# A change to a kernel

A Trainium2 kernel in raw Bass. Each change is traced through the code before it is run; then its result is given, and at the end why.

## The inputs

From the reference program:

~~~python
D_MODEL = 1024
BATCH = 1
SEQ = 256
DEPTH = 2
N_MEM = 256
EPS = 1e-6
ATTN_HEADS = 8
ATTN_KV_HEADS = 2
ATTN_REP = ATTN_HEADS // ATTN_KV_HEADS
ATTN_HEAD_DIM = 64
ATTN_WIDTH = ATTN_HEADS * ATTN_HEAD_DIM
ATTN_KV_WIDTH = ATTN_KV_HEADS * ATTN_HEAD_DIM
WINDOW = 128
ATTN_BLOCK = 128
S5_WIDTH = 512
S5_GROUP = 16
S5_GROUPS = S5_WIDTH // S5_GROUP
S5_STATE = 64
S5_DT_MIN = 0.001
S5_DT_MAX = 0.1
SSD_INNER = D_MODEL
SSD_HEAD_DIM = 64
SSD_HEADS = SSD_INNER // SSD_HEAD_DIM
SSD_GROUPS = 2
SSD_STATE = 64
SSD_CONV = 4
SSD_CHUNK = 128
SSD_CONV_DIM = SSD_INNER + 2 * SSD_GROUPS * SSD_STATE
N_BRANCH = 3
IN_COLS = ATTN_WIDTH + 2 * ATTN_KV_WIDTH + S5_WIDTH + SSD_INNER + SSD_CONV_DIM + SSD_HEADS + N_BRANCH * D_MODEL
XA_HEADS = 4
XA_HEAD_DIM = 64
XA_WIDTH = XA_HEADS * XA_HEAD_DIM
PEER_HEADS = 8
PEER_KEY_DIM = 256
PEER_N_KEYS = 128
PEER_N_EXPERTS = PEER_N_KEYS * PEER_N_KEYS
PEER_TOPK = 16
PEER_TOKEN_BLOCK = 128
~~~

The reference program's inputs, by name, type and shape:

~~~text
x: float32 [1, 256, 1024]
mem: float32 [1, 256, 1024]
norm_mix: float32 [2, 1024]
w_in: float32 [2, 1024, 6672]
attn_sinks: float32 [2, 8]
s5_lambda_re: float32 [2, 32, 64]
s5_lambda_im: float32 [2, 32, 64]
s5_log_dt: float32 [2, 32]
s5_b_re: float32 [2, 32, 64, 16]
s5_b_im: float32 [2, 32, 64, 16]
s5_c_re: float32 [2, 32, 16, 64]
s5_c_im: float32 [2, 32, 16, 64]
s5_d: float32 [2, 512]
s5_glu_a: float32 [2, 512, 1024]
s5_glu_b: float32 [2, 512, 1024]
ssd_conv_w: float32 [2, 4, 1280]
ssd_conv_b: float32 [2, 1280]
ssd_dt_bias: float32 [2, 16]
ssd_a_log: float32 [2, 16]
ssd_d: float32 [2, 16]
ssd_norm: float32 [2, 1024]
w_attn_out: float32 [2, 512, 1024]
w_ssd_out: float32 [2, 1024, 1024]
w_o: float32 [2, 1024, 1024]
norm_xattn: float32 [2, 1024]
norm_mem: float32 [2, 1024]
xa_wq: float32 [2, 1024, 256]
xa_wkv: float32 [2, 1024, 512]
xa_wo: float32 [2, 256, 1024]
norm_ffn: float32 [2, 1024]
peer_wq: float32 [2, 1024, 2048]
peer_k1: float32 [2, 128, 128]
peer_k2: float32 [2, 128, 128]
peer_u: float32 [2, 16384, 1024]
peer_v: float32 [2, 16384, 1024]
norm_final: float32 [1024]
~~~

## The kernel

This version passes the check below. Parts that the changes do not touch are left out, as marked.

~~~python
from contextlib import ExitStack
import math
import numpy as np
import concourse.bass as bass
from concourse import mybir
from concourse.alu_op_type import AluOpType as ALU
F32, F32R, U32, I32 = mybir.dt.float32, mybir.dt.float32r, mybir.dt.uint32, mybir.dt.int32
ACT = mybir.ActivationFunctionType
AX = mybir.AxisListType
P = 128
D = 1024
SEQ = 256
TT = SEQ // P
KT = D // P
HALF = 512
EPS = 1e-6
HEADS, KVH, REP, HD = 8, 2, 4, 64
# ... lines 18 to 21 left out
EXPERTS = NKEYS * NKEYS
MAGIC = 12582912.0
TWO_PI = 6.283185
# ... lines 25 to 37 stand in the diff
_at = 0
for _name, _n in (("lr", 16), ("li", 16), ("ldt", 16), ("bre", 256), ("bim", 256), ("cre", 256), ("cim", 256),
                  ("s5d", 4), ("convw", 40), ("convb", 10), ("g_mix", 8), ("g_x", 8), ("g_mem", 8), ("g_ssd", 8),
                  ("dtb", 16), ("alog", 16), ("ssdd", 16), ("sinks", 8), ("wdt", 128), ("k1", 128), ("k2", 128)):
# ... lines 42 to 50 left out
SLOTS = 8
ROW = 2 * D
class Signal:
    def __init__(self, sem, per, pre=0):
        self.sem, self.per, self.pre = sem, per, pre
    def at(self, layer, k):
        return layer * self.per + (k + self.pre)
def build(nc, depth, x_d, mem_d, units_d, wq_d, par_d, const_d, gffn_d, gfin_d, table_d, memT_d, out_d):
    ctx = ExitStack()
    with ctx:
        def sb(name, shape, dt=F32):
            return ctx.enter_context(nc.sbuf_tensor(name, shape, dt))
        def sig(name, per, pre=0):
            return Signal(ctx.enter_context(nc.semaphore(name)), per, pre)
# ... lines 65 to 73 left out
        arena = sb("arena", [P, SLOTS * ROW])
        gates = sb("gates", [P, 16 * SEQ])
        zs = sb("zs", [P, TT, D])
        uT = sb("uT", [P, 4, SEQ])
# ... lines 78 to 80 left out
        def cst(name):
            return const[:, CCOLS[name][0]:CCOLS[name][1]]
        def pr(name):
            return par[:, COLS[name][0]:COLS[name][1]]
        def cut(t, start, *shape):
            n = int(np.prod(shape))
            v = t[:, start:start + n]
            if len(shape) == 2:
                v = v.rearrange("p (a b) -> p a b", b=shape[1])
            if len(shape) == 3:
                v = v.rearrange("p (a b c) -> p a b c", b=shape[1], c=shape[2])
            return v
        ident, later, upto = cst("ident"), cst("later"), cst("upto")
        sc0, sc1 = cut(gates, 0, HEADS, P), cut(gates, 1024, HEADS, 2 * P)
# ... lines 95 to 101 stand in the diff
        xbcT, xbcC = cut(arena, 2304, 10, SEQ + 3), cut(arena, 13824, 10, SEQ)
        bb = cut(arena, 15136, 3, 256)
        S5N = 4 * SEQ
        rot_r, rot_i, tmp1, tmp2 = (cut(arena, 4896 + i * S5N, 4, SEQ) for i in range(4))
        sn, cs = [cut(arena, 8992 + i * S5N, 4, SEQ) for i in (0, 2)], [cut(arena, 8992 + i * S5N, 4, SEQ) for i in (1, 3)]
# ... lines 107 to 134 left out
        mx, nmx, sums, sinkd, esink = tiny(2, 8), tiny(2, 8), tiny(2, 8), tiny(2, 8), tiny(2, 8)
# ... lines 136 to 143 left out
        layer_base = tiny(1)
# ... lines 145 to 153 left out
        eid = sb("eid", [P, 16])
        idx_next = sb("idx_next", [P, TT, 16], U32)
        idx = sb("idx", [P, TT, 16], U32)
        psum = ctx.enter_context(nc.psum_tensor("psum", [P, 8, HALF], F32))
        PJ, M = [psum[:, i, :] for i in range(2)], [psum[:, i, :] for i in range(2, 8)]
# ... lines 159 to 161 left out
        par_in = sig("par_in", 16)
        gnat_in = sig("gnat_in", 16)
        unit_in = [sig(f"unit_in{r}", 16 * UNITS // RING) for r in range(RING)]
        wq_in = sig("wq_in", 16 * PH)
        row_in = [sig(f"row_in{s}", 16 * PH * TT * TOPK // SLOTS) for s in range(SLOTS)]
        out_done = sig("out_done", 0)
        ms_ready, root_ready = sig("ms_ready", 4, 1), sig("root_ready", 4, 1)
# ... lines 169 to 176 stand in the diff
        memT_in, hm_ready, wdt_ready = sig("memT_in", 16), sig("hm_ready", 1, 1), sig("wdt_ready", 1)
# ... lines 178 to 184 stand in the diff
        ys5_pre, ys5_gelu, ys5_ready = sig("ys5_pre", 4), sig("ys5_gelu", 1), sig("ys5_ready", 1)
        conv_ready, silu_ready = sig("conv_ready", 2), sig("silu_ready", 2)
# ... lines 187 to 212 left out
        def _(sp):
            sp.dma_start(par[:, :], par_d[0]).then_inc(par_in.sem, 16)
# ... lines 215 to 221 left out
            sp.dma_start(memT_d.rearrange("p (k t) -> p k t", k=KT), memT0).then_inc(memT_out.sem, 16)
            with sp.Fori(0, depth) as L:
                for n in range(UNITS):
                    sp.wait_ge(lo_ready.sem, lo_ready.at(L, n + 1))
                    sp.dma_start(ring[:, n % RING, :], units_d[L * UNITS + (n + RING)]).then_inc(
                        unit_in[n % RING].sem, 16)
                    if n == U_SSD:
                        sp.wait_ge(xn_ready.sem, xn_ready.at(L, 4))
# ... lines 230 to 237 left out
                sp.dma_start(memT, memT_d.rearrange("p (k t) -> p k t", k=KT)).then_inc(memT_in.sem, 16)
                sp.wait_ge(sk_full.sem, sk_full.at(L, PH))
                sp.dma_start(par[:, :], par_d[L + 1]).then_inc(par_in.sem, 16)
            sp.wait_ge(hn_ready.sem, depth)
            sp.dma_start(gnat, gfin_d.partition_broadcast(P)).then_inc(gnat_in.sem, 16)
            sp.wait_ge(xn_ready.sem, xn_ready.at(depth, 2))
# ... lines 244 to 247 left out
            sp.wait_ge(par_in.sem, 16 * (depth + 1))
        @block.gpsimd
        def _(pool):
# ... lines 251 to 262 left out
            def into_tiles(dst, src, scale):
                for g in range(2):
                    last = nc.gpsimd.tensor_scalar(
                        dst[64 * g:64 * g + 64, :, 16 * g:16 * g + 16],
                        src.rearrange("p (j i) -> p j i", i=16)[64 * g:64 * g + 64, :, :], scale, 0.0, ALU.mult, ALU.add)
                return last
            with pool.Fori(0, depth) as L:
                def weights_lo(n0, n1):
                    for n in range(n0, n1):
                        pool.wait_ge(hi_ready.sem, hi_ready.at(L, n + 1))
                        nc.gpsimd.tensor_tensor(w_lo[:, n % RING, :], ring[:, n % RING, :],
# ... lines 274 to 296 stand in the diff
        @block.tensor
        def _(pe):
# ... lines 299 to 303 left out
            def transposes(xn_at, full):
                for tt in range(TT):
                    pe.wait_ge(xn_ready.sem, xn_at(tt + 1))
# ... lines 307 to 311 left out
            def at(s, k):
                return s.at(0, k)
            def unit(n):
                pe.wait_ge(lo_ready.sem, at(lo_ready, n + 1))
                return w_hi[:, n % RING, :], w_lo[:, n % RING, :]
            def job(j):
# ... lines 318 to 323 stand in the diff
            ALLP = slice(None)
            def tile_T(out, w, i, kts, src, k0=0):
                for kt in range(kts):
                    q = (i * kts + kt) * P
                    m = product(out, both(w, ALLP, slice(q, q + P)), both(src, ALLP, k0 + kt, ALLP),
                                kt == 0, kt == kts - 1)
                return m
            def columns_T(j, n, src):
                out = job(j)
                for i in range(2):
                    tile_T(out[:, i * SEQ:(i + 1) * SEQ], unit(n + i), 0, KT, src).then_inc(unit_used.sem, 1)
            def narrow_T(j, n, k0):
# ... lines 336 to 338 left out
                m.then_inc(unit_used.sem, 1)
            def rows_N(banks, n, units, kts, cols, src):
                for v in range(units):
                    w = unit(n + v)
                    for tt in range(TT):
                        for k in range(kts):
                            m = product(banks[tt], both(src, ALLP, kts * v + k, slice(tt * P, (tt + 1) * P)),
                                        both(w, ALLP, slice(k * cols, (k + 1) * cols)),
                                        v == 0 and k == 0, v == units - 1 and k == kts - 1)
                    m.then_inc(unit_used.sem, 1)
# ... lines 349 to 351 left out
            def memory_values():
                out, halves = job(J_XV), (unit(U_XV), unit(U_XV + 1))
                for tt in range(TT):
                    for kt in range(KT):
# ... lines 356 to 358 left out
                        if tt == TT - 1 and kt % 4 == 3:
                            m.then_inc(unit_used.sem, 1)
# ... lines 361 to 395 left out
            with pe.Fori(0, depth) as L:
                at = lambda s, k: s.at(L, k)
# ... lines 398 to 424 stand in the diff
                    t.then_inc(zT_full.sem, 1)
# ... lines 426 to 431 stand in the diff
                        for b in range(4):
                            r = slice(32 * b, 32 * b + 32)
                            m = nc.tensor.matmul(M[b][:, part * SEQ:(part + 1) * SEQ], Zflat[part][r, c * P:(c + 1) * P],
                                                 uT[r, c, :], start=True, stop=True)
# ... lines 436 to 441 stand in the diff
                        for b in range(4):
                            m = nc.tensor.matmul(M[4 + c % 2][32 * b:32 * b + 32, 0:SEQ], mat[:, 4 * c + b, :],
# ... lines 444 to 461 stand in the diff
                for G in range(KVH):
                    for j in range(REP):
                        t = nc.tensor.transpose(M[2 + G][:, j * P:(j + 1) * P], sc0[:, 4 * G + j, :], ident)
# ... lines 465 to 478 left out
                pe.wait_ge(p_ready.sem, p_ready.at(L, 2))
                for kb in range(TT):
                    for G in range(KVH):
                        for j in range(REP):
# ... lines 483 to 488 stand in the diff
                    for kb in range(TT):
# ... lines 490 to 497 stand in the diff
                        for i in range(4):
                            t = nc.tensor.transpose(M[2 * c + half][:, i * P:(i + 1) * P],
# ... lines 500 to 563 left out
                pe.wait_ge(hT_ready.sem, hT_ready.at(L, 8))
                for i in range(4):
                    columns_T(J_SSD + i, U_SSD + 2 * i, hT)
                pe.wait_ge(merged_ready.sem, merged_ready.at(L, 1))
                for c in range(2):
                    rows_N([job(J_WO + 2 * c), job(J_WO + 2 * c + 1)], U_WO + 4 * c, 4, 2, HALF, bT)
# ... lines 570 to 576 stand in the diff
                        m = nc.tensor.matmul(M[2 * tt + h % 2][:, (h // 2) * SEQ:(h // 2 + 1) * SEQ],
                                             qxT[r, h // 2, tt * P:(tt + 1) * P], kxT[r, h // 2, :], start=True, stop=True)
                    m.then_inc(sx_full.sem, 1)
# ... lines 580 to 602 left out
                pe.wait_ge(hT_ready.sem, hT_ready.at(L, 16))
# ... lines 604 to 610 left out
        def _(act):
            A = nc.scalar.activation
            def norm_root(need, done):
                act.wait_ge(ms_ready.sem, need)
                A(root, ms, ACT.Sqrt).then_inc(root_ready.sem, 1)
# ... lines 616 to 626 left out
            def memory_hi(n, at):
                act.wait_ge(unit_in[n].sem, at(unit_in[n], 16))
                A(w_hi[:, n, :], ring[:, n, :], ACT.Copy).then_inc(hi_ready.sem, 1)
            def memory_out(j, at):
# ... lines 631 to 644 stand in the diff
            with act.Fori(0, depth) as L:
                made = [RING]
                def weights_hi(upto):
                    for n in range(made[0], min(upto, UNITS)):
                        act.wait_ge(unit_in[n % RING].sem, unit_in[n % RING].at(L, 16 * (n // RING + 1)))
                        if n >= RING:
                            act.wait_ge(unit_used.sem, unit_used.at(L, n - RING + 1))
                        A(w_hi[:, n % RING, :], ring[:, n % RING, :], ACT.Copy).then_inc(hi_ready.sem, 1)
                        made[0] = n + 1
                def evac(j, out, func=ACT.Copy, **kw):
                    weights_hi(UNITS_OF_JOB[j] + 3)
                    act.wait_ge(unit_used.sem, unit_used.at(L, UNITS_OF_JOB[j]))
# ... lines 657 to 665 stand in the diff
                    for b in range(4):
                        A(phi[:, b, :], cst("time"), ACT.Copy, scale=th2pi[:, 4 * c + b:4 * c + b + 1])
                    act.drain()
                    A(turn, phi, ACT.Copy, bias=MAGIC).then_inc(phi_ready.sem, 1)
                def trig(c):
                    act.wait_ge(frac_ready.sem, frac_ready.at(L, c + 1))
                    if c >= 2:
                        act.wait_ge(state_ready.sem, state_ready.at(L, c - 1))
# ... lines 674 to 707 stand in the diff
                A(b_hi[:, 4:8, :], uT[:, :, :], ACT.Gelu_apprx_tanh)
                act.drain()
                A(uT[:, :, :], uT[:, :, :], ACT.Gelu_apprx_tanh).then_inc(ys5_gelu.sem, 1)
                evac(J_Z + 2, zs[:, 0, HALF:D], ACT.Silu)
                evac(J_Z + 3, zs[:, 1, HALF:D], ACT.Silu)
                for G in range(2):
                    act.wait_ge(pT_full.sem, pT_full.at(L, G + 1))
                    A(pT0[:, G * HALF:(G + 1) * HALF], M[2 + G][:, :], ACT.Copy).then_inc(pT_ready.sem, 1)
                act.wait_ge(dt_arg.sem, dt_arg.at(L, 1))
                A(sp_e, sp_a, ACT.Exp, scale=-1.0)
                A(nega, pr("alog"), ACT.Exp).then_inc(dt_exp.sem, 1)
                act.wait_ge(dt_one.sem, dt_one.at(L, 1))
                A(sp_l, sp_d, ACT.Ln).then_inc(dt_log.sem, 1)
                for q in range(4):
                    act.wait_ge(pT_full.sem, pT_full.at(L, 3 + q))
                    A(pT1[:, q // 2, (q % 2) * HALF:(q % 2 + 1) * HALF], M[q][:, :], ACT.Copy).then_inc(pT_ready.sem, 1)
# ... lines 724 to 729 left out
                for c in range(2):
                    for half in range(2):
                        act.wait_ge(xs_full.sem, xs_full.at(L, 2 * c + half + 1))
                        A(xsn[:, c, half * HALF:(half + 1) * HALF], M[2 * c + half][:, :], ACT.Copy).then_inc(xs_ready.sem, 1)
# ... lines 734 to 750 left out
                A(s0, M[0][:, :], ACT.Copy).then_inc(s0_ready.sem, 1)
                weights_hi(UNITS_OF_JOB[J_ATTN + 1] + 3)
                decays(1)
                for n in range(4):
                    freed = proj_free[(J_ATTN + n) % 2]
                    act.wait_ge(freed.sem, freed.at(L, (J_ATTN + n) // 2 + 1))
# ... lines 757 to 768 left out
                for tt in range(TT):
                    act.wait_ge(mxx_ready.sem, mxx_ready.at(L, tt + 1))
                    for h in range(XH):
                        A(scx[:, tt, h, :], M[2 * tt + h // 2][:, (h % 2) * SEQ:(h % 2 + 1) * SEQ], ACT.Exp,
                          scale=HD ** -0.5, bias=mxx[:, tt, h:h + 1], accum_out=sumx[:, tt, h:h + 1])
                    A(small[:, 799:800], small[:, 799:800], ACT.Copy).then_inc(expx_ready.sem, 1)
                    act.drain()
                for tt in range(TT):
                    for kb in range(TT):
                        act.wait_ge(pTx_full.sem, pTx_full.at(L, 2 * tt + kb + 1))
                        A(pTx[:, tt, :, :].rearrange("p h k -> p (h k)")[:, kb * HALF:(kb + 1) * HALF],
                          M[(4, 0)[tt] + kb][:, :], ACT.Copy).then_inc(pTx_ready.sem, 1)
                assert made[0] == UNITS
                def peer_hi(h):
                    act.wait_ge(wq_in.sem, wq_in.at(L, h * 16 + 16))
                    A(w_hi[:, 0:2, :], wq, ACT.Copy).then_inc(wq_hi.sem, 1)
                def peer_out(h):
                    act.wait_ge(qh_full.sem, qh_full.at(L, h + 1))
                    A(qh, PJ[0][:, :].rearrange("p (a t) -> p a t", a=2), ACT.Copy).then_inc(qh_ready.sem, 1)
                    act.wait_ge(sk_full.sem, sk_full.at(L, h + 1))
                    A(sk, PJ[1][:, :].rearrange("p (r k) -> p r k", r=4), ACT.Copy).then_inc(sk_ready.sem, 1)
                def peer_exp(h, tt):
                    act.wait_ge(top_ready.sem, top_ready.at(L, h * TT + (tt + 1)))
                    A(gnext[:, tt, :], gnext[:, tt, :], ACT.Exp, accum_out=psum16[:, tt:tt + 1])
                    A(small[:, 799:800], small[:, 799:800], ACT.Copy).then_inc(topexp_ready.sem, 1)
# ... lines 794 to 824 left out
                act.wait_ge(unit_used.sem, unit_used.at(L, U_XO))
# ... lines 826 to 839 left out
        def _(dve):
            V = nc.vector
            TS, TTn, STT = V.tensor_scalar, V.tensor_tensor, V.scalar_tensor_tensor
            def bc(ap, axis, shape):
                return ap.unsqueeze(axis).to_broadcast(shape)
            def norm_sums(src):
# ... lines 846 to 849 left out
                TS(ms, ssq, 1.0 / D, EPS, ALU.mult, ALU.add).then_inc(ms_ready.sem, 1)
            def norm_rows(src, root_at, gain=None):
# ... lines 852 to 854 left out
                for tt in range(TT):
                    if gain is None:
                        TS(xn[:, tt, :], src[:, tt, :], rstd[:, tt:tt + 1], None, ALU.mult).then_inc(xn_ready.sem, 1)
                    else:
                        i = STT(xn[:, tt, :], src[:, tt, :], rstd[:, tt:tt + 1], gain, ALU.mult, ALU.mult)
                        i.then_inc(xn_ready.sem, 1)
# ... lines 861 to 867 left out
            def norm_T(full_at, gain, tiles=range(TT), hi=h_hi, lo=h_lo):
                for tt in tiles:
                    for half in range(2):
# ... lines 871 to 882 left out
                        i.then_inc(hT_ready.sem, 1)
# ... lines 884 to 902 left out
            def memory_lo(n, at):
                dve.wait_ge(hi_ready.sem, at(hi_ready, n + 1))
                TTn(w_lo[:, n, :], ring[:, n, :], w_hi[:, n, :].bitcast(F32), ALU.subtract).then_inc(lo_ready.sem, 1)
            def s5_small():
                exp_exact(dts5, pr("ldt"))
                TTn(la, pr("lr"), dts5, ALU.mult)
                TTn(th, pr("li"), dts5, ALU.mult)
                dve.drain()
                TS(th2pi, th, 1.0 / (2 * math.pi), None, ALU.mult)
                dve.drain()
                TS(t16a, th2pi, MAGIC, MAGIC, ALU.add, ALU.subtract)
                dve.drain()
                TTn(ang, th2pi, t16a, ALU.subtract).then_inc(s5_arg.sem, 1)
                exp_exact(mag, la)
            V.memset(layer_base, 0.0)
            V.memset(small[:, 798:800], 0.0)
            dve.wait_ge(par_in.sem, 16)
            dve.wait_ge(mem_in.sem, 16)
            norm(memN, 1)
# ... lines 922 to 930 stand in the diff
                for half in range(2):
                    r = 2 * tt + half
                    V.max(topv[:, r, 0:8], sk[:, r, :])
# ... lines 934 to 947 left out
            def routing_pairs(h, tt):
# ... lines 949 to 961 left out
                TS(gnext[:, tt, :], ctop[:, tt, :], ctop[:, tt, 0:1], None, ALU.subtract).then_inc(top_ready.sem, 1)
# ... lines 963 to 984 left out
            def publish(L, h, tt):
# ... lines 986 to 989 left out
                V.tensor_copy(idx[:, tt, :], idx_next[:, tt, :]).then_inc(idx_ready.sem, 1)
                dve.drain()
            def query_rest(L, h):
                dve.wait_ge(wq_hi.sem, wq_hi.at(L, h + 1))
                TTn(w_lo[:, 0:TT, :], wq, w_hi[:, 0:TT, :].bitcast(F32), ALU.subtract).then_inc(wq_lo.sem, 1)
            def peer_head(L, h, more, convert):
                for tt in range(TT):
                    for k in range(TOPK):
# ... lines 998 to 1000 left out
                        V.tensor_tensor_reduce(out=junk, in0=rows[:, s, 0:D], in1=xn[:, tt, :], scale=1.0, scalar=0.0,
                                               op0=ALU.mult, op1=ALU.add, accum_out=act_dot[:, k:k + 1]).then_inc(
# ... lines 1003 to 1015 left out
                        if not more and tt == 0 and k == 3:
                            dve.wait_ge(par_in.sem, par_in.at(L, 32))
# ... lines 1018 to 1027 left out
                        if not more and tt == 0 and k == 11:
                            TTn(b_lo[:, :, :], memT, b_hi[:, :, :].bitcast(F32), ALU.subtract).then_inc(hm_ready.sem, 1)
# ... lines 1030 to 1036 left out
            with dve.Fori(0, depth) as L:
# ... lines 1038 to 1040 left out
                def fractions(c):
                    dve.wait_ge(phi_ready.sem, phi_ready.at(L, c + 1))
                    STT(turn, turn, MAGIC, phi, ALU.subtract, ALU.subtract).then_inc(frac_ready.sem, 1)
# ... lines 1044 to 1075 left out
                TTn(bb[:, 0, :], bb[:, 0, :], bb[:, 2, :], ALU.subtract)
                dve.drain()
                TTn(b3(bb[:, 2, :]), bre, wi3, ALU.mult)
                dve.drain()
# ... lines 1080 to 1107 stand in the diff
                        ys5_pre.sem, 1)
                for c in range(4):
                    br, bi, S, C = psum[:, 2:6, 0:SEQ], psum[:, 2:6, SEQ:2 * SEQ], sn[c % 2], cs[c % 2]
# ... lines 1111 to 1117 left out
                    TTn(rot_r, rot_r, tmp2, ALU.add)
                    TTn(rot_i, rot_i, tmp1, ALU.subtract)
                    dve.drain()
                    for v in (rot_r, rot_i):
# ... lines 1122 to 1129 stand in the diff
                    TTn(xr_, rot_r, C, ALU.mult)
                    TTn(tmp1, rot_i, S, ALU.mult)
                    TTn(xi_, rot_r, S, ALU.mult)
                    TTn(tmp2, rot_i, C, ALU.mult)
# ... lines 1134 to 1153 stand in the diff
                    for c in range(10):
                        src = xbcT[:, c, k:k + SEQ]
                        if k == 0:
                            TS(xbcC[:, c, :], src, cw[:, c, 0:1], pr("convb")[:, c:c + 1], ALU.mult, ALU.add)
# ... lines 1158 to 1170 left out
                TTn(b_lo[:, 4:8, :], uT[:, :, :], b_hi[:, 4:8, :].bitcast(F32), ALU.subtract).then_inc(ys5_ready.sem, 1)
# ... lines 1172 to 1180 left out
                TS(sp_d, sp_e, 1.0, None, ALU.add).then_inc(dt_one.sem, 1)
# ... lines 1182 to 1193 left out
                STT(ad, dts, -1.0, bc(nega, 1, [P, TT, 16]), ALU.mult, ALU.mult).then_inc(ad_ready.sem, 1)
# ... lines 1195 to 1198 left out
                TTn(cbm, M[5][:, :].rearrange("p (q l) -> p q l", q=4), bc(upto, 1, [P, 4, P]), ALU.mult).then_inc(
                    cb_ready.sem, 1)
                dve.drain()
                for c in range(2):
                    if c == 1:
                        dve.wait_ge(diff_full.sem, diff_full.at(L, 4))
                    TTn(adU, bc(ad[:, c, :], 2, [P, SSDH, P]), bc(upto, 1, [P, SSDH, P]), ALU.mult).then_inc(
# ... lines 1206 to 1209 left out
                    if c == 0:
                        dve.drain()
                        dve.wait_ge(misc_ready.sem, misc_ready.at(L, 1))
                        TTn(h3(xdec), h3(xdt[:, 0, :]), bc(dec0, 2, [P, SSDH, HD]), ALU.mult).then_inc(xdec_ready.sem, 1)
                    if c == 1:
                        for i in range(4):
                            dve.wait_ge(unit_used.sem, unit_used.at(L, UNITS_OF_JOB[J_ATTN + i]))
                            TTn(mergedT[:, 2 * i:2 * i + 2, :], PJ[(J_ATTN + i) % 2][:, :].rearrange(
                                "p (a t) -> p a t", a=2), gT[:, 2 * i:2 * i + 2, :], ALU.mult).then_inc(
                                    proj_free[(J_ATTN + i) % 2].sem, 1)
# ... lines 1220 to 1239 left out
                def s5_branch(i):
                    jb, ja = J_GLU + 2 * i, J_GLU + 2 * i + 1
                    dve.wait_ge(proj_free[jb % 2].sem, proj_free[jb % 2].at(L, jb // 2 + 1))
                    dve.wait_ge(unit_used.sem, unit_used.at(L, UNITS_OF_JOB[ja]))
                    TTn(ytmp[:, 0:HALF], PJ[ja % 2][:, :], sgate[:, i % 2, :], ALU.mult).then_inc(proj_free[ja % 2].sem, 1)
# ... lines 1245 to 1260 left out
                for i in range(4):
                    dve.wait_ge(unit_used.sem, unit_used.at(L, UNITS_OF_JOB[J_SSD + i]))
                    yv = ytmp[:, 0:HALF].rearrange("p (a t) -> p a t", a=2)
                    TTn(yv, PJ[(J_SSD + i) % 2][:, :].rearrange("p (a t) -> p a t", a=2),
                        gT[:, 2 * i:2 * i + 2, :], ALU.mult).then_inc(proj_free[(J_SSD + i) % 2].sem, 1)
# ... lines 1266 to 1271 left out
                def add_to_x(j, tt, c):
                    dve.wait_ge(unit_used.sem, unit_used.at(L, UNITS_OF_JOB[j]))
                    q = slice(c * HALF, (c + 1) * HALF)
                    TTn(x[:, tt, q], x[:, tt, q], PJ[j % 2][:, :], ALU.add).then_inc(proj_free[j % 2].sem, 1)
# ... lines 1276 to 1281 left out
                for tt in range(TT):
# ... lines 1283 to 1287 left out
                    TS(mxx[:, tt, :], sumx[:, tt, :], -HD ** -0.5, None, ALU.mult).then_inc(mxx_ready.sem, 1)
                for tt in range(TT):
# ... lines 1290 to 1292 left out
                    TTn(scx[:, tt, :, :], scx[:, tt, :, :], bc(sumx[:, tt, :], 2, [P, XH, SEQ]), ALU.mult).then_inc(
# ... lines 1294 to 1309 left out
                V.tensor_copy(eid[:, 0:1], layer_base).then_inc(hn_ready.sem, 1)
# ... lines 1311 to 1328 left out
def constants():
# ... lines 1330 to 1336 left out
    dist = i[:, None] - np.arange(2 * P)[None, :] + P
# ... lines 1338 to 1341 left out
def lay_out(a, depth):
    f = lambda n: np.asarray(a[n])[:depth]
    w_in = f("w_in")
    L = depth
# ... lines 1346 to 1348 left out
    def by_tiles(w, per):
        t = tiles(w)
        l, n, p, k, c = t.shape
        return t.reshape(l, n // per, per, p, k * c).transpose(0, 1, 3, 2, 4).reshape(l, n // per, P, UNIT)
    def by_rows(w, kts, cols):
        l, k, n = w.shape
        t = w.reshape(l, k // (kts * P), kts, P, n // cols, cols).transpose(0, 4, 1, 3, 2, 5)
        return t.reshape(l, -1, P, UNIT)
    q = w_in[:, :, 0:512].reshape(L, D, KVH, REP, HD).transpose(0, 1, 3, 2, 4).reshape(L, D, 512)
    k, v = w_in[:, :, 512:640], w_in[:, :, 640:768]
    u, z, xbc = w_in[:, :, 768:1280], w_in[:, :, 1280:2304], w_in[:, :, 2304:3584]
    wdt, gat = w_in[:, :, 3584:3600], w_in[:, :, 3600:6672]
    wao = f("w_attn_out").reshape(L, KVH, REP, HD, D).transpose(0, 2, 1, 3, 4).reshape(L, 512, D)
# ... lines 1362 to 1368 stand in the diff
    assert units.shape[1] == UNITS
    units = np.concatenate([units.reshape(L * UNITS, P, UNIT), np.zeros((RING, P, UNIT), np.float32)])
    wq = f("peer_wq")
    wq = wq.reshape(L, KT, P, PH, 256).transpose(0, 3, 2, 1, 4).reshape(L * PH, P, 2 * UNIT)
# ... lines 1373 to 1414 left out
~~~

## The check

Each version is built for the chip and then run in the instruction-level simulator with its race detector on. The run must end, and the outputs must be finite and agree with the reference within bounds. A version can fail by a data race, a semaphore race, a deadlock, NaN or inf, wrong values, a read of memory that it has not written, or a refusal by the build. The simulator fills memory that was never written with NaN and refuses most reads of bytes that still belong to an earlier tile.

## Change 1, to the kernel above

~~~diff
--- before.py
+++ after.py
@@ -25,13 +25,14 @@
 FAR = 1e30
 UNIT = 1024
 RING = 4
-U_XK, U_XV, U_QKVUX, U_Z, U_GAB, U_ATTN, U_GC, U_GLU, U_SSD, U_WO, U_XQ, U_XO = (
+U_XK, U_XV, U_UQKVX, U_Z, U_GAB, U_ATTN, U_GC, U_GLU, U_SSD, U_WO, U_XQ, U_XO = (
     0, 2, 4, 24, 32, 48, 52, 60, 68, 76, 84, 86)
 UNITS = 88
-J_XK, J_XV, J_QKVUX, J_Z, J_GAB, J_ATTN, J_GC, J_GLU, J_SSD, J_WO, J_XQ, J_XO = (
-    0, 1, 2, 12, 16, 24, 28, 32, 40, 44, 48, 49)
-JOBS = 53
-UNITS_OF_JOB = ([2, 4] + [2 * n + 6 for n in range(10)] + [28, 28, 32, 32] + [34 + 2 * n for n in range(8)]
+J_XK, J_XV, J_U, J_Q, J_KV, J_SC, J_X, J_Z, J_GAB, J_ATTN, J_GC, J_GLU, J_SSD, J_WO, J_XQ, J_XO = (
+    0, 1, 2, 4, 6, 7, 13, 18, 22, 30, 34, 38, 46, 50, 54, 55)
+JOBS = 59
+UNITS_OF_JOB = ([2, 4] + [2 * n + 6 for n in range(5)] + [None] * 6 + [2 * n + 16 for n in range(5)]
+                + [28, 28, 32, 32] + [34 + 2 * n for n in range(8)]
                 + [49, 50, 51, 52] + [54, 56, 58, 60] + [61 + n for n in range(8)] + [70, 72, 74, 76]
                 + [80, 80, 84, 84] + [86] + [87, 87, 88, 88])
 COLS = {}
@@ -95,7 +96,7 @@
         pT0 = cut(gates, 3072, HEADS * P)
         pT1 = cut(arena, 8992, TT, HEADS * P)
         gT = cut(gates, 0, 16, SEQ)
-        qT, kT, vN = cut(arena, 4896, REP, SEQ), cut(arena, 5920, SEQ), cut(arena, 2048, TT, P)
+        qT, kT, vN = cut(arena, 2304, REP, SEQ), cut(arena, 3328, SEQ), cut(arena, 2048, TT, P)
         kxT, vx = cut(kvx, 0, 2, SEQ), cut(kvx, HALF, TT, SEQ)
         Zr, Zi, Cr, Ci = (cut(arena, 512 * i, S5TILES, 32) for i in range(4))
         Zflat = [cut(arena, 512 * i, 4 * P) for i in range(2)]
@@ -169,8 +170,8 @@
         xn_ready = sig("xn_ready", 8, 2)
         xT_full, hT_ready = sig("xT_full", 16, 4), sig("hT_ready", 16, 4)
         hi_ready, lo_ready, unit_used = sig("hi_ready", UNITS), sig("lo_ready", UNITS), sig("unit_used", UNITS)
-        proj_free = [sig("proj_free0", 27), sig("proj_free1", 26)]
-        score_full, score_read = sig("score_full", 4), sig("score_read", 1)
+        proj_free = [sig("proj_free0", (JOBS + 1) // 2), sig("proj_free1", JOBS // 2)]
+        score_full = sig("score_full", 6)
         max_ready, exp_ready, p_ready = sig("max_ready", 2), sig("exp_ready", 2), sig("p_ready", 2)
         pT_full, pT_ready = sig("pT_full", 6), sig("pT_ready", 6)
         o_full, oT_ready = sig("o_full", 2), sig("oT_ready", 2)
@@ -178,7 +179,7 @@
         wdt_rounded = sig("wdt_rounded", 1)
         memT_made, memT_out = sig("memT_made", 0), sig("memT_out", 0)
         s5_arg, s5_trig = sig("s5_arg", 1, 1), sig("s5_trig", 1, 1)
-        bb_ready, frames_ready = sig("bb_ready", 1), sig("frames_ready", 1)
+        bb_ready, frames_ready = sig("bb_ready", 1), sig("frames_ready", 2)
         zT_full, zT_ready = sig("zT_full", 2), sig("zT_ready", 2)
         phi_ready, frac_ready, trig_ready = sig("phi_ready", 4), sig("frac_ready", 4), sig("trig_ready", 4)
         bu_full, bu_read, state_ready, y_full = sig("bu_full", 4), sig("bu_read", 4), sig("state_ready", 4), sig("y_full", 4)
@@ -274,23 +275,22 @@
                                                 w_hi[:, n % RING, :].bitcast(F32), ALU.subtract).then_inc(lo_ready.sem, 1)
                 weights_lo(4, 6)
                 pool.wait_ge(par_in.sem, par_in.at(L, 16))
-                pool.wait_ge(hT_ready.sem, hT_ready.at(L, 4))
+                pool.wait_ge(xn_ready.sem, xn_ready.at(L, 2))
                 nc.gpsimd.sem_inc(gather_go.sem, 1)
                 nc.gpsimd.memset(arena[:, 0:2048], 0.0)
-                pool.drain()
-                weights_lo(6, 9)
-                pool.drain()
-                into_tiles(Cr, pr("cre"), 1.0)
-                into_tiles(Ci, pr("cim"), -1.0)
-                pool.drain()
-                weights_lo(9, 11)
+                weights_lo(6, 8)
                 pool.wait_ge(bb_ready.sem, bb_ready.at(L, 1))
                 nc.gpsimd.sem_inc(gather_go.sem, 1)
                 pool.drain()
                 into_tiles(Zr, bb[:, 0, :], 1.0)
                 into_tiles(Zi, bb[:, 1, :], 1.0).then_inc(frames_ready.sem, 1)
                 pool.drain()
-                weights_lo(11, UNITS)
+                weights_lo(8, 10)
+                pool.drain()
+                into_tiles(Cr, pr("cre"), 1.0)
+                into_tiles(Ci, pr("cim"), -1.0).then_inc(frames_ready.sem, 1)
+                pool.drain()
+                weights_lo(10, UNITS)
                 gathers(L, 0, True)
                 with pool.Fori(1, PH) as h:
                     gathers(L, h, False)
@@ -318,6 +318,8 @@
                 if j >= 2:
                     pe.wait_ge(proj_free[j % 2].sem, at(proj_free[j % 2], j // 2))
                 return PJ[j % 2]
+            def out_of(j):
+                pe.wait_ge(proj_free[j % 2].sem, at(proj_free[j % 2], j // 2 + 1))
             def both(t, *at):
                 return tuple(v[at] for v in t)
             hT, bT = (h_hi, h_lo), (b_hi, b_lo)
@@ -398,27 +400,8 @@
                 transposes(lambda k: xn_ready.at(L, k), xT_full)
                 pe.wait_ge(hT_ready.sem, hT_ready.at(L, 4))
                 for n in range(2):
-                    columns_T(J_QKVUX + n, U_QKVUX + 2 * n, hT)
-                out = job(J_QKVUX + 2)
-                tile_T(out[:, 0:SEQ], unit(U_QKVUX + 4), 0, KT, hT).then_inc(unit_used.sem, 1)
-                rows_N([out[:, SEQ + tt * P:SEQ + (tt + 1) * P] for tt in range(TT)], U_QKVUX + 5, 1, KT, P, hT)
-                pe.wait_ge(proj_free[0].sem, proj_free[0].at(L, 3))
-                pe.wait_ge(proj_free[1].sem, proj_free[1].at(L, 2))
-                for G in range(KVH):
-                    g = slice(64 * G, 64 * G + 64)
-                    for j in range(REP):
-                        m = nc.tensor.matmul(M[G][:, j * P:(j + 1) * P], qT[g, j, 0:P], kT[g, 0:P], start=True, stop=True)
-                    m.then_inc(score_full.sem, 1)
-                for G in range(KVH):
-                    g = slice(64 * G, 64 * G + 64)
-                    for j in range(REP):
-                        m = nc.tensor.matmul(M[2 + 2 * G + j // 2][:, (j % 2) * SEQ:(j % 2 + 1) * SEQ], qT[g, j, P:SEQ],
-                                             kT[g, :], start=True, stop=True)
-                    m.then_inc(score_full.sem, 1)
-                for n in range(3, 5):
-                    columns_T(J_QKVUX + n, U_QKVUX + 2 * n, hT)
+                    columns_T(J_U + n, U_UQKVX + 2 * n, hT)
                 pe.wait_ge(frames_ready.sem, frames_ready.at(L, 1))
-                pe.wait_ge(score_read.sem, score_read.at(L, 1))
                 for part in range(2):
                     for c in range(4):
                         t = nc.tensor.transpose(M[part][:, c * P:(c + 1) * P], Zflat[part][:, c * P:(c + 1) * P], ident)
@@ -426,6 +409,8 @@
                 def s5_inputs(c):
                     if c == 0:
                         pe.wait_ge(zT_ready.sem, zT_ready.at(L, 2))
+                        for j in (J_U, J_U + 1):
+                            out_of(j)
                     else:
                         pe.wait_ge(bu_read.sem, bu_read.at(L, c))
                     for part in range(2):
@@ -436,6 +421,8 @@
                     m.then_inc(bu_full.sem, 1)
                 def s5_outputs(c):
                     pe.wait_ge(state_ready.sem, state_ready.at(L, c + 1))
+                    if c == 0:
+                        pe.wait_ge(frames_ready.sem, frames_ready.at(L, 2))
                     if c >= 2:
                         pe.wait_ge(ys5_pre.sem, ys5_pre.at(L, c - 1))
                     for part, (mat, val) in enumerate(((Cr, xr_), (Ci, xi_))):
@@ -444,18 +431,36 @@
                                                  val[:, b, :], start=(part == 0), stop=(part == 1))
                     m.then_inc(y_full.sem, 1)
                 s5_inputs(0)
-                columns_T(J_QKVUX + 5, U_QKVUX + 10, hT)
+                for n in range(2):
+                    columns_T(J_Q + n, U_UQKVX + 4 + 2 * n, hT)
                 s5_inputs(1)
-                for n in range(6, 8):
-                    columns_T(J_QKVUX + n, U_QKVUX + 2 * n, hT)
+                out = job(J_KV)
+                tile_T(out[:, 0:SEQ], unit(U_UQKVX + 8), 0, KT, hT).then_inc(unit_used.sem, 1)
+                rows_N([out[:, SEQ + tt * P:SEQ + (tt + 1) * P] for tt in range(TT)], U_UQKVX + 9, 1, KT, P, hT)
+                for j in (J_Q, J_Q + 1, J_KV):
+                    out_of(j)
+                for G in range(KVH):
+                    g, out = slice(64 * G, 64 * G + 64), job(J_SC + G)
+                    for j in range(REP):
+                        m = nc.tensor.matmul(out[:, j * P:(j + 1) * P], qT[g, j, 0:P], kT[g, 0:P], start=True, stop=True)
+                    m.then_inc(score_full.sem, 1)
+                for q in range(4):
+                    g, out = slice(64 * (q // 2), 64 * (q // 2) + 64), job(J_SC + 2 + q)
+                    for j in range(2):
+                        m = nc.tensor.matmul(out[:, j * SEQ:(j + 1) * SEQ], qT[g, 2 * (q % 2) + j, P:SEQ], kT[g, :],
+                                             start=True, stop=True)
+                    m.then_inc(score_full.sem, 1)
                 s5_outputs(0)
                 s5_inputs(2)
-                for n in range(8, 10):
-                    columns_T(J_QKVUX + n, U_QKVUX + 2 * n, hT)
+                for n in range(2):
+                    columns_T(J_X + n, U_UQKVX + 10 + 2 * n, hT)
                 s5_outputs(1)
                 s5_inputs(3)
+                for n in range(2, 4):
+                    columns_T(J_X + n, U_UQKVX + 10 + 2 * n, hT)
+                s5_outputs(2)
+                columns_T(J_X + 4, U_UQKVX + 18, hT)
                 rows_N([job(J_Z), job(J_Z + 1)], U_Z, 4, 2, HALF, hT)
-                s5_outputs(2)
                 s5_outputs(3)
                 rows_N([job(J_Z + 2), job(J_Z + 3)], U_Z + 4, 4, 2, HALF, hT)
                 pe.wait_ge(p_ready.sem, p_ready.at(L, 1))
@@ -483,6 +488,8 @@
                             t = nc.tensor.transpose(M[2 * kb + G][:, j * P:(j + 1) * P],
                                                     sc1[:, 4 * G + j, kb * P:(kb + 1) * P], ident)
                         t.then_inc(pT_full.sem, 1)
+                for n in range(2):
+                    columns_T(J_GAB + n, U_GAB + 2 * n, hT)
                 pe.wait_ge(pT_ready.sem, pT_ready.at(L, 6))
                 pe.wait_ge(oT_ready.sem, oT_ready.at(L, 1))
                 for G in range(KVH):
@@ -490,8 +497,6 @@
                         m = nc.tensor.matmul(M[4][64 * G:64 * G + 64, :], vN[:, kb, 64 * G:64 * G + 64],
                                              pT1[:, kb, G * HALF:(G + 1) * HALF], start=(kb == 0), stop=(kb == 1))
                 m.then_inc(o_full.sem, 1)
-                for n in range(2):
-                    columns_T(J_GAB + n, U_GAB + 2 * n, hT)
                 pe.wait_ge(silu_ready.sem, silu_ready.at(L, 2))
                 for c in range(2):
                     for half in range(2):
@@ -570,7 +575,7 @@
                 transposes(lambda k: xn_ready.at(L, 4 + k), xT_full)
                 pe.wait_ge(hT_ready.sem, hT_ready.at(L, 12))
                 columns_T(J_XQ, U_XQ, hT)
-                pe.wait_ge(proj_free[0].sem, proj_free[0].at(L, J_XQ // 2 + 1))
+                out_of(J_XQ)
                 for tt in range(TT):
                     for h in range(XH):
                         r = slice(64 * (h % 2), 64 * (h % 2) + 64)
@@ -631,14 +636,14 @@
                 act.wait_ge(unit_used.sem, at(unit_used, UNITS_OF_JOB[j]))
                 A((kxT, vx)[j], PJ[j][:, :].rearrange("p (a b) -> p a b", a=2), ACT.Copy).then_inc(proj_free[j].sem, 1)
             norm_root(1, 1)
+            for n in range(RING):
+                memory_hi(n, lambda s, k: s.at(0, k))
             for tt in range(TT):
                 for half in range(2):
                     act.wait_ge(hT_ready.sem, 2 * tt + half + 1)
                     A(memT0[:, 4 * half:4 * half + 4, tt * P:(tt + 1) * P], M[2 * tt + half][:, :].rearrange(
                         "p (i t) -> p i t", i=4), ACT.Copy).then_inc(memT_made.sem, 1)
             s5_angles(1)
-            for n in range(RING):
-                memory_hi(n, lambda s, k: s.at(0, k))
             for j in (J_XK, J_XV):
                 memory_out(j, lambda s, k: s.at(0, k))
             act.wait_ge(memT_out.sem, 16)
@@ -657,9 +662,8 @@
                     n = out.shape
                     src = PJ[j % 2][:, :] if len(n) == 2 else PJ[j % 2][:, :].rearrange("p (a b) -> p a b", a=n[1])
                     A(out, src, func, **kw).then_inc(proj_free[j % 2].sem, 1)
-                act.wait_ge(par_in.sem, par_in.at(L, 16))
+                norm_root(ms_ready.at(L, 1), 1)
                 weights_hi(2 * RING)
-                norm_root(ms_ready.at(L, 1), 1)
                 A(wdt_hi[:, :], pr("wdt"), ACT.Copy).then_inc(wdt_rounded.sem, 1)
                 def turns(c):
                     act.drain()
@@ -674,34 +678,40 @@
                     sin_cos(turn, sn[c % 2], cs[c % 2], turn, -1.0).then_inc(trig_ready.sem, 1)
                 turns(0)
                 trig(0)
-                evac(J_QKVUX + 0, qT[:, 0:2, :], scale=HD ** -0.5)
-                evac(J_QKVUX + 1, qT[:, 2:4, :], scale=HD ** -0.5)
-                weights_hi(UNITS_OF_JOB[J_QKVUX + 2] + 3)
-                act.wait_ge(unit_used.sem, unit_used.at(L, UNITS_OF_JOB[J_QKVUX + 2]))
-                A(kT, PJ[0][:, 0:SEQ], ACT.Copy)
-                A(vN, PJ[0][:, SEQ:2 * SEQ].rearrange("p (a b) -> p a b", a=TT), ACT.Copy).then_inc(
-                    proj_free[0].sem, 1)
+                evac(J_U, uT[:, 0:2, :])
+                evac(J_U + 1, uT[:, 2:4, :])
                 turns(1)
-                evac(J_QKVUX + 3, uT[:, 0:2, :])
-                evac(J_QKVUX + 4, uT[:, 2:4, :])
                 for part in range(2):
                     act.wait_ge(zT_full.sem, zT_full.at(L, part + 1))
                     A(Zflat[part], M[part][:, :], ACT.Copy).then_inc(zT_ready.sem, 1)
+                evac(J_Q, qT[:, 0:2, :], scale=HD ** -0.5)
                 trig(1)
+                evac(J_Q + 1, qT[:, 2:4, :], scale=HD ** -0.5)
                 turns(2)
+                weights_hi(UNITS_OF_JOB[J_KV] + 3)
+                act.wait_ge(unit_used.sem, unit_used.at(L, UNITS_OF_JOB[J_KV]))
+                kv = PJ[J_KV % 2]
+                A(kT, kv[:, 0:SEQ], ACT.Copy)
+                A(vN, kv[:, SEQ:2 * SEQ].rearrange("p (a b) -> p a b", a=TT), ACT.Copy).then_inc(
+                    proj_free[J_KV % 2].sem, 1)
+                for q in range(6):
+                    act.wait_ge(score_full.sem, score_full.at(L, q + 1))
+                    dst = sc0[:, 4 * q:4 * q + 4, :] if q < 2 else sc1[:, 2 * q - 4:2 * q - 2, :]
+                    A(dst, PJ[(J_SC + q) % 2][:, :].rearrange("p (h k) -> p h k", h=4 if q < 2 else 2), ACT.Copy).then_inc(
+                        proj_free[(J_SC + q) % 2].sem, 1)
+                trig(2)
+                turns(3)
+                evac(J_X, xbcT[:, 0:2, 3:3 + SEQ])
+                evac(J_X + 1, xbcT[:, 2:4, 3:3 + SEQ])
+                trig(3)
                 for tt in range(TT):
                     act.wait_ge(max_ready.sem, max_ready.at(L, tt + 1))
                     s = (sc0, sc1)[tt]
                     for h in range(HEADS):
                         A(s[:, h, :], s[:, h, :], ACT.Exp, bias=nmx[:, tt, h:h + 1], accum_out=sums[:, tt, h:h + 1])
                     A(esink[:, tt, :], sinkd[:, tt, :], ACT.Exp).then_inc(exp_ready.sem, 1)
-                    evac(J_QKVUX + 5 + tt, xbcT[:, 2 * tt:2 * tt + 2, 3:3 + SEQ])
-                evac(J_QKVUX + 7, xbcT[:, 4:6, 3:3 + SEQ])
-                trig(2)
-                turns(3)
-                evac(J_QKVUX + 8, xbcT[:, 6:8, 3:3 + SEQ])
-                evac(J_QKVUX + 9, xbcT[:, 8:10, 3:3 + SEQ])
-                trig(3)
+                    evac(J_X + 2 + tt, xbcT[:, 4 + 2 * tt:6 + 2 * tt, 3:3 + SEQ])
+                evac(J_X + 4, xbcT[:, 8:10, 3:3 + SEQ])
                 evac(J_Z, zs[:, 0, 0:HALF], ACT.Silu)
                 evac(J_Z + 1, zs[:, 1, 0:HALF], ACT.Silu)
                 act.wait_ge(ys5_pre.sem, ys5_pre.at(L, 4))
@@ -922,9 +932,9 @@
             norm_T(lambda k: k, pr("g_mem"), hi=b_hi, lo=b_lo)
             dve.drain()
             V.tensor_copy(eid[:, 3:4], layer_base).then_inc(hm_ready.sem, 1)
-            s5_small()
             for n in range(RING):
                 memory_lo(n, lambda s, k: s.at(0, k))
+            s5_small()
             dve.wait_ge(const_in.sem, 16)
             dve.wait_ge(x_in.sem, 16)
             def routing_halves(h, tt):
@@ -1080,28 +1090,35 @@
                 TTn(bb[:, 1, :], bb[:, 1, :], bb[:, 2, :], ALU.add).then_inc(bb_ready.sem, 1)
                 dve.wait_ge(wdt_rounded.sem, wdt_rounded.at(L, 1))
                 TTn(wdt_lo[:, :], pr("wdt"), wdt_hi[:, :].bitcast(F32), ALU.subtract).then_inc(wdt_ready.sem, 1)
-                for G in range(KVH):
-                    dve.wait_ge(score_full.sem, score_full.at(L, G + 1))
-                    for h in range(REP * G, REP * G + REP):
-                        STT(sc0[:, h, :], cst("dist")[:, P:2 * P], -2.0 ** (-8 * (h + 1) / HEADS),
-                            M[G][:, (h % REP) * P:(h % REP + 1) * P], ALU.mult, ALU.add)
-                for G in range(KVH):
-                    dve.wait_ge(score_full.sem, score_full.at(L, 3 + G))
-                    for h in range(REP * G, REP * G + REP):
-                        i = STT(sc1[:, h, :], cst("dist"), -2.0 ** (-8 * (h + 1) / HEADS),
-                                M[2 + h // 2][:, (h % 2) * SEQ:(h % 2 + 1) * SEQ], ALU.mult, ALU.add)
-                i.then_inc(score_read.sem, 1)
-                dve.drain()
-                for tt in range(TT):
-                    V.tensor_reduce(mx[:, tt, :], (sc0, sc1)[tt], AX.X, ALU.max)
-                dve.drain()
-                for tt in range(TT):
-                    TTn(mx[:, tt, :], mx[:, tt, :], pr("sinks"), ALU.max)
-                dve.drain()
-                for tt in range(TT):
-                    TTn(sinkd[:, tt, :], pr("sinks"), mx[:, tt, :], ALU.subtract)
-                    TS(nmx[:, tt, :], mx[:, tt, :], -1.0, None, ALU.mult).then_inc(max_ready.sem, 1)
                 fractions(1)
+                def attention_scores():
+                    for tt in range(TT):
+                        for j in (J_SC + 4 * tt, J_SC + 4 * tt + 1):
+                            dve.wait_ge(proj_free[j % 2].sem, proj_free[j % 2].at(L, j // 2 + 1))
+                        V.tensor_copy(eid[:, 2:3], layer_base)
+                        s = (sc0, sc1)[tt]
+                        for h in range(HEADS):
+                            STT(s[:, h, :], cst("dist")[:, (1 - tt) * P:2 * P], -2.0 ** (-8 * (h + 1) / HEADS), s[:, h, :],
+                                ALU.mult, ALU.add)
+                    dve.drain()
+                    for tt in range(TT):
+                        V.tensor_reduce(mx[:, tt, :], (sc0, sc1)[tt], AX.X, ALU.max)
+                    dve.drain()
+                    for tt in range(TT):
+                        TTn(mx[:, tt, :], mx[:, tt, :], pr("sinks"), ALU.max)
+                    dve.drain()
+                    for tt in range(TT):
+                        TTn(sinkd[:, tt, :], pr("sinks"), mx[:, tt, :], ALU.subtract)
+                        TS(nmx[:, tt, :], mx[:, tt, :], -1.0, None, ALU.mult).then_inc(max_ready.sem, 1)
+                def probabilities():
+                    for tt in range(TT):
+                        dve.wait_ge(exp_ready.sem, exp_ready.at(L, tt + 1))
+                        TTn(sums[:, tt, :], sums[:, tt, :], esink[:, tt, :], ALU.add)
+                        dve.drain()
+                        V.reciprocal(sums[:, tt, :], sums[:, tt, :])
+                        dve.drain()
+                        s = (sc0, sc1)[tt]
+                        TTn(s, s, bc(sums[:, tt, :], 2, [P, HEADS, P * (tt + 1)]), ALU.mult).then_inc(p_ready.sem, 1)
                 def s5_out(c):
                     dve.wait_ge(y_full.sem, y_full.at(L, c + 1))
                     STT(uT[:, c, :], uT[:, c, :], pr("s5d")[:, c:c + 1], M[4 + c % 2][:, 0:SEQ], ALU.mult, ALU.add).then_inc(
@@ -1122,8 +1139,6 @@
                         for b in range(4):
                             V.tensor_tensor_scan(v[:, b, :], mag[:, 4 * c + b:4 * c + b + 1].to_broadcast([P, SEQ]),
                                                  v[:, b, :], 0.0, ALU.mult, ALU.add)
-                    if c < 2:
-                        fractions(c + 2)
                     if c >= 1:
                         s5_out(c - 1)
                     dve.drain()
@@ -1134,20 +1149,17 @@
                     dve.drain()
                     TTn(xr_, xr_, tmp1, ALU.subtract)
                     TTn(xi_, xi_, tmp2, ALU.add).then_inc(state_ready.sem, 1)
-                    if c == 0:
-                        for tt in range(TT):
-                            dve.wait_ge(exp_ready.sem, exp_ready.at(L, tt + 1))
-                            TTn(sums[:, tt, :], sums[:, tt, :], esink[:, tt, :], ALU.add)
-                            dve.drain()
-                            V.reciprocal(sums[:, tt, :], sums[:, tt, :])
-                            dve.drain()
-                            s = (sc0, sc1)[tt]
-                            TTn(s, s, bc(sums[:, tt, :], 2, [P, HEADS, P * (tt + 1)]), ALU.mult).then_inc(p_ready.sem, 1)
+                    if c < 2:
+                        fractions(c + 2)
+                    if c == 1:
+                        attention_scores()
+                    if c == 3:
+                        probabilities()
                     dve.drain()
                 V.memset(xbcT[:, :, 0:3], 0.0)
                 cw = pr("convw").rearrange("p (c k) -> p c k", k=4)
-                dve.wait_ge(proj_free[1].sem, proj_free[1].at(L, 6))
-                dve.wait_ge(proj_free[0].sem, proj_free[0].at(L, 6))
+                for j in (J_X + 3, J_X + 4):
+                    dve.wait_ge(proj_free[j % 2].sem, proj_free[j % 2].at(L, j // 2 + 1))
                 V.tensor_copy(eid[:, 1:2], layer_base)
                 dve.drain()
                 for k in range(4):
@@ -1362,7 +1374,7 @@
     wkv = f("xa_wkv")
     glu = np.stack([by_tiles(f("s5_glu_b"), 2), by_tiles(f("s5_glu_a"), 2)], 2).reshape(L, -1, P, UNIT)
     units = np.concatenate([
-        by_tiles(wkv[:, :, :256], 1), by_rows(wkv[:, :, 256:], 4, 256), by_tiles(np.concatenate([q, k, v, u, xbc], 2), 1),
+        by_tiles(wkv[:, :, :256], 1), by_rows(wkv[:, :, 256:], 4, 256), by_tiles(np.concatenate([u, q, k, v, xbc], 2), 1),
         by_rows(z, 2, 512), by_tiles(gat[:, :, :2 * D], 1), by_tiles(wao, 2), by_tiles(gat[:, :, 2 * D:], 1), glu,
         by_tiles(f("w_ssd_out"), 1), by_rows(f("w_o"), 2, 512), by_tiles(f("xa_wq"), 1), by_rows(f("xa_wo"), 2, 512),
     ], 1)
~~~

### Trace

1. Hunks in order.
- Constants: `U_UQKVX`; six score jobs `J_SC`=7..12; `J_X`=13; later jobs +6; `JOBS`=59.
- `qT` to arena 2304, `kT` to 3328.
- `proj_free` periods from `JOBS`; `score_full` 6; `score_read` gone; `frames_ready` 2.
- Pool: memset gated by `xn_ready`; `Cr`/`Ci` filled later.
- PE: `out_of`; order u, Z transposes, q, kv, scores in `PJ`, xbc; `frames_ready` 2 wait; two `J_GAB` jobs earlier; `out_of(J_XQ)`.
- ACT: `memory_hi` earlier; `par_in` wait removed; score copies into `sc0`/`sc1`.
- DVE: `memory_lo` before `s5_small`; `attention_scores`, `probabilities`, `fractions` moved; conv waits.
- Host: unit order u, q, k, v, xbc.

2. Counts. `UNITS_OF_JOB`: jobs 2..6 give 6, 8, 10, 12, 14; 7..12 None; 13..17 give 16..24; 18 gives 28; length 2+5+6+5+4+8+4+4+8+4+4+1+4=59. Even jobs 0..58 number 30, odd 29, matching the periods. The shift of 6 keeps bank parity from `J_Z` on. Host tiles: u units 4-7, q 8-11, k 12, v 13, xbc 14-23; PE offsets +0, +4, +8, +9, +10 from 4 agree. No printed `evac` uses a None entry. Literal `proj_free` counts in left-out lines cannot be checked.

3. Aliasing. `qT` 2304..3328 and `kT` 3328..3584 lie inside `xbcT` 2304..4894. Can `evac(J_X)` overwrite them under the score matmuls? ACT first passes `score_full.at(L, 6)`, raised on the last score matmul; the Trainium skill, TensorE: Matmul & The Clock Gate, states that matmuls end in program order. DVE's `memset(xbcT[:, :, 0:3])` follows its waits on jobs 11 and 12, whose copies follow `score_full` 5 and 6. `vN` ends at 2304, disjoint. Both writers are ordered.

4. Score jobs. Job 7: `PJ[1]`, waits `proj_free1` 3 (jobs 1, 3, 5). Job 8: `PJ[0]`, waits `proj_free0` 4, the `vN` copy. Job 9 waits `proj_free1` 4, the copy of job 7. Job 12 waits `proj_free0` 6, job 10. Job 13 waits `proj_free1` 6. Each bank sees one row tile per job, and a semaphore stands between jobs, so neither ACT nor another row tile shares the bank. `out_of` 4, 5, 6 wait for 3, 3, 4, covering `qT`, `kT`, `vN`. Heads: PE q holds head 4(q//2)+2(q%2)+j = 2q+j; ACT index q+2 writes `sc1[:, 2q:2q+2]`, shape [2,256]; `sc0` takes [4,128]. The mapping equals the old one.

5. `attention_scores`. tt=0 waits jobs 7, 8 (`proj_free1` 4, `proj_free0` 5); tt=1 waits jobs 11, 12 (6 and 7), cumulative counts that include 9 and 10. All increments in this range come from ACT. The `dist` slices are P:2P and 0:2P, as before; both inputs are SBUF from partition 0. A `dve.drain()` precedes the reduce. `eid[:, 2:3]` is written twice by one engine with the same value and no printed reader. `probabilities` keeps its `exp_ready` waits.

6. Progress, first part. ACT `weights_hi(8)` needs `unit_used` 4 from the memory jobs. Pool makes lo 4-7, waits `bb_ready`, fills Z, `frames_ready` 1. `evac(J_U+1)` makes hi 9, 10 needing `unit_used` 6, 7, both inside jobs 2-3. PE transposes into `M[0]`, `M[1]`: without `score_read`, the last reader is `norm_T`, covered by `hT_ready` 4. `s5_inputs(0)` has `out_of` for `uT`. `trig(1)` needs `fractions(1)`, which needs `turns(1)`, earlier on ACT. `turns(2)` needs only `unit_used` 12, reached before `s5_inputs(1)`, so `fractions(2)` at the end of c=0 proceeds. `weights_hi(17)` needs `unit_used` 13, raised by the k tile. No cycle here.

7. Progress, second part. DVE c=1 blocks in `s5_out(0)` on `y_full` 1. PE reaches `s5_outputs(0)` after the scores, which need only ACT copies, then `state_ready` 1 and `frames_ready` 2 (Pool needs hi 8, 9). `trig(2)`, `turns(3)` release `fractions(3)`. `trig(3)` needs `state_ready` 2; `max_ready` follows at c=1. `s5_inputs(3)` needs `bu_read` 3 from c=2, whose trig inputs are done. `evac` 15, 16, 17 make hi up to 22, 24, 26 needing `unit_used` 19, 21, 23, each raised by the first unit of that job. Job 19 waits `proj_free1` 9, job 17's evac. Conv waits give 9 and 9, jobs 16 and 17. `exp_ready` 2 precedes `probabilities` at c=3. The chain completes.

8. `turn`/`phi`. `fractions(c+2)` writes `turn` after `phi_ready`, raised after the `act.drain()` in `turns` that follows the previous `trig`. `trig(2)` overwrites `sn[0]` after `state_ready` 1, raised behind a drain that follows the reads of S and C. Ordered in both directions.

9. Removed `par_in` wait on ACT. `pr("wdt")` is now read after `norm_root(ms_ready.at(L, 1))`. L=0: DVE passed `par_in` 16 before any norm. L=1: DVE passed `par_in.at(0, 32)` in `peer_head` before raising that `ms_ready`. The order survives through DVE.

10. Pool memset of arena 0:2048 at `xn_ready.at(L, 2)`. That value follows ACT's root, hence ACT's `memT_out` wait and DVE's reads of `rows` in the previous layer. The drain dropped after the memset is replaced by the one before `into_tiles(Zr)`. `Cr`, `Ci` (1024..2048) are disjoint from `Zflat` (0..1024), which ACT rewrites meanwhile. A drain separates the two `frames_ready` increments; `gather_go` still gets two. The places of `xn` and `memN` are left out.

11. Prelude. `memory_hi` needs only `unit_in`; `memory_lo` needs `hi_ready`, now raised before ACT blocks on `hT_ready` or `s5_angles`. The swap on both engines is consistent.

12. Earlier `J_GAB`. Jobs 22, 23 wait for the evacs of 20, 21, which precede the pT copies on ACT. They use units 32-35. `evac(J_Z+2)` makes hi up to 34; hi 35 comes with `weights_hi(37)` in `evac(J_GAB)`. PE therefore cannot raise `o_full` 2 until ACT reaches that call. A wait on `o_full` 2 ahead of it would hang; the deciding lines 724-729 are left out. On the printed lines ACT's earlier waits (`pT_full` 6, `dt_arg`, `dt_one`) do not hang on PE work past this point. A first `gT` block would fall on `sc0`, whose transposes ACT has seen through `pT_full`.

13. Weighing. No printed line gives a certain fault. The riskiest new access is the `xbcT` write over `qT`/`kT`, closed by `act.wait_ge(score_full.sem, score_full.at(L, q + 1))` at q=5. The open points are a hang at unit 35 (step 12) and the earlier memset (step 10), both resting on unseen lines. The version is expected to pass.

Verdict before the run: it passes the check (chance of passing: 75 in 100).

### Result

The version failed with a data race.

~~~text
RaceCondition: Single-core race (core 0)
WRITE(eid) without proper synchronization with prior op WRITE(eid) which is DVE instruction #164, but this WRITE is only synchronized with DVE instructions through #160.
Prior Instruction I-7339 : DVE TensorCopy wait:S[proj_free0]>=R[DVE_tmp_7336] out=[dt.float32@eid_set+2:[[16, 128], [1, 1]]] in=[dt.float32@small_set+778:[[800, 128], [1, 1]]] 
Current Instruction I-7354 : DVE TensorCopy wait:S[proj_free0]>=R[DVE_tmp_7351] out=[dt.float32@eid_set+2:[[16, 128], [1, 1]]] in=[dt.float32@small_set+778:[[800, 128], [1, 1]]] 
~~~

## Trying a fix

Both lines of the message are DVE TensorCopy writes of `eid` at offset 2, that is `V.tensor_copy(eid[:, 2:3], layer_base)`, which the change put inside the `tt` loop of `attention_scores`. I-7339 is DVE instruction #164, the copy at tt=0; I-7354 is the copy at tt=1, known to be ordered only behind DVE instructions through #160. Between them stand the eight `STT` of the first tile and two `proj_free` waits, whose increments come from ACT and say nothing of this DVE write. The first `dve.drain()` follows the loop. Step 5 saw the double write and took one engine and one value as enough. A completion point is needed between the copies. Draining at the end of each iteration supplies it, keeps the drain before `tensor_reduce`, and needs no further column of `eid`, whose left-out uses are unknown. The copies into columns 0, 1 and 3 stand in no such undrained loop.

~~~diff
--- before.py
+++ after.py
@@ -1101,5 +1101,5 @@
                             STT(s[:, h, :], cst("dist")[:, (1 - tt) * P:2 * P], -2.0 ** (-8 * (h + 1) / HEADS), s[:, h, :],
                                 ALU.mult, ALU.add)
-                    dve.drain()
+                        dve.drain()
                     for tt in range(TT):
                         V.tensor_reduce(mx[:, tt, :], (sc0, sc1)[tt], AX.X, ALU.max)
~~~

The drain after the first tile's eight `STT` completes copy #164 before the copy at tt=1, and the second pass still drains before the reductions. No semaphore count or space total changes, and a drain waits only for DVE's own earlier work, so it adds no cycle. The next layer's copy lies behind many drains. The remaining risk is a fault hidden so far, chiefly the earlier `J_GAB` jobs against left-out ACT lines. A pass is more likely than not. Chance of passing: 77 in 100.

The patched version passed the check.

The run confirms that a completion point between the trips ends the race and that the check finds no second fault; the patched version was not run on a chip. The drain cures the race by ordering the two copies. Since both copies store the same value, it changes no result that the kernel computes. A drain just before the copy would serve too, with the one before `tensor_reduce` kept.

## Why change 1 failed

The check asks that a VectorE write be synchronized with an earlier write of the same bytes, even one by VectorE itself. The Trainium skill, PSUM — Partial Sum Buffer, calls the VectorE queue strict FIFO, and both copies store the same `layer_base`, so either order leaves the same bytes: only the checker objects (not run on a chip). Before the change each printed copy into `eid` inside the layer loop stood once in a trip, with drains between one trip's copy and the next.

The trace in hindsight. Step 5 found the pair and dismissed it: "`eid[:, 2:3]` is written twice by one engine with the same value and no printed reader." It assumed without checking that queue order on one engine, or an equal value, counts as ordering two writes. The nearby `V.tensor_copy(eid[:, 1:2], layer_base)` is followed at once by a drain, which marked the difference. Step 13 then left the pair out of the weighing, and its "No printed line gives a certain fault" is false for this check: the printed loop holds the fault.

The open points of steps 10 and 12 remain in the patched version and did not fail its run.

To carry over. When a change in raw Bass makes one engine other than TensorE write the same bytes twice, as a fixed destination inside a loop does, even in a placeholder copy, check for a completion point between the writes: a drain, or a wait that is ordered after the first write's completion, directly or through another engine. Without one the race detector counts two such writes, off TensorE, as unordered, whatever value they store.
